# A change to a kernel

A Trainium2 kernel in Tile. Each change is traced through the code before it is run; then its result is given, and at the end why.

## The inputs

From the reference program:

~~~python
D_MODEL = 1024
BATCH = 1
SEQ = 1024
DEPTH = 2
HEAD_DIM = 64
NSA_HEADS = 8
NSA_KV_HEADS = 2
CMP_LEN = 32
CMP_STRIDE = 16
SEL_LEN = 64
SEL_TOPK = 16
NSA_WINDOW = 512
SWA_HEADS = 8
SWA_KV_HEADS = 2
SWA_WINDOW = 128
Q_BLOCK = 128
MLSTM_HEADS = 4
MLSTM_QK_DIM = 128
MLSTM_V_DIM = 256
MLSTM_CHUNK = 64
CONV_WIDTH = 4
FFN_HIDDEN = -(-8 * D_MODEL // (3 * 256)) * 256
RMS_EPS = 1e-6
NEG_INF = -1e30
FORCE_SCORE = 1e9
NSA_REP = NSA_HEADS // NSA_KV_HEADS
SWA_REP = SWA_HEADS // SWA_KV_HEADS
AB_SPLITS = (NSA_HEADS * HEAD_DIM,) + (NSA_KV_HEADS * HEAD_DIM,) * 6 + (NSA_HEADS * 3, SWA_HEADS * HEAD_DIM, SWA_KV_HEADS * HEAD_DIM, SWA_KV_HEADS * HEAD_DIM)
AB_IN = sum(AB_SPLITS)
AB_MIX = (NSA_HEADS + SWA_HEADS) * HEAD_DIM
C_SPLITS = (2 * MLSTM_HEADS * MLSTM_QK_DIM, MLSTM_HEADS * MLSTM_V_DIM, MLSTM_HEADS * MLSTM_V_DIM, MLSTM_HEADS, MLSTM_HEADS)
C_IN = sum(C_SPLITS)
C_MIX = MLSTM_HEADS * MLSTM_V_DIM
kernel_name = 'nsa_swasink_mlstm_hybrid'
~~~

The reference program's inputs, by name, type and shape:

~~~text
x: float32 [1, 1024, 1024]
norm_mix: float32 [2, 1024]
norm_ffn: float32 [2, 1024]
ffn_w_gate: float32 [2, 1024, 2816]
ffn_w_up: float32 [2, 1024, 2816]
ffn_w_down: float32 [2, 2816, 1024]
ab_w_in: float32 [1, 1024, 2072]
ab_gate_bias: float32 [1, 24]
nsa_pos_k: float32 [1, 32, 64]
nsa_pos_v: float32 [1, 32, 64]
nsa_cmp_k_w1: float32 [1, 2048, 64]
nsa_cmp_k_w2: float32 [1, 64, 64]
nsa_cmp_v_w1: float32 [1, 2048, 64]
nsa_cmp_v_w2: float32 [1, 64, 64]
swa_sinks: float32 [1, 8]
ab_w_out: float32 [1, 1024, 1024]
c_w_in: float32 [1, 1024, 3080]
c_conv_w: float32 [1, 4, 1024]
c_conv_b: float32 [1, 1024]
c_igate_bias: float32 [1, 4]
c_fgate_bias: float32 [1, 4]
c_w_out: float32 [1, 1024, 1024]
final_norm: float32 [1024]
~~~

## The kernel

This version passes the check below. Parts that the changes do not touch are left out, as marked.

~~~python
import numpy as np
import concourse.bass as bass
import concourse.tile as tile
from concourse import mybir
from concourse.masks import make_identity
from itertools import chain
F32 = mybir.dt.float32
F32R = mybir.dt.float32r
AF = mybir.ActivationFunctionType
OP = mybir.AluOpType
AX = mybir.AxisListType
PSUM = bass.MemoryType.PSUM
D, T, P, H5 = 1024, 1024, 128, 512
NC = D // P
FFN = 2816
NEG = -1e30
EPS = 1e-6
ORDER = (3, 2, 1, 0)
PAGES = {"x": 16, "h": 16, "k": 20, "w": 12, "q": 8}
PAGE = 520
OX = (("k", "k"), ("k", "q"), ("k", "x"), ("k", "x"))
class Net:
    def __init__(self, tc, a, out):
        self.tc, self.nc, self.a, self.out = tc, tc.nc, a, out
        self.attn = False
    def page(self, tag, name, dt=F32, w=H5):
        n = PAGES[tag]
        t = self.pg.tile([P, 2 * PAGE if tag == "x" else PAGE], dt, name=name, tag=tag, bufs=n)
        return t[:, :w]
    def pair(self, tag, name):
        if tag == "x":
            t = self.page("x", name, F32R, w=2 * H5)
            return t[:, :H5], t[:, H5:]
        return self.page(tag, name, F32R), self.page(tag, name, F32R)
    def acc(self, name="acc"):
        if self.attn == "sinks":
            return self.ps.tile([P, H5], F32, name=name, tag="pb", bufs=3)
        if self.attn:
            return self.ps.tile([P, H5], F32, name=name, tag="pa", bufs=2)
        return self.ps.tile([P, H5], F32, name=name, tag="acc", bufs=3)
    def tmp_ps(self, name="tp"):
        if self.attn:
            return self.ps.tile([P, H5], F32, name=name, tag="T", bufs=2)
        return self.ps.tile([P, H5], F32, name=name, tag="tp", bufs=3)
    def setup(self, ctx):
        tc, nc = self.tc, self.nc
        self.cst = ctx.enter_context(tc.tile_pool(name="cst", bufs=1))
        self.wp = ctx.enter_context(tc.tile_pool(name="wp", bufs=2))
        self.pg = ctx.enter_context(tc.tile_pool(name="pg", bufs=1))
        self.sm = ctx.enter_context(tc.tile_pool(name="sm", bufs=4))
        self.ps = ctx.enter_context(tc.tile_pool(name="ps", bufs=4, space=PSUM))
        self.dr = ctx.enter_context(tc.tile_pool(name="dr", bufs=1, space=bass.MemoryType.DRAM))
    def consts(self):
        nc, a = self.nc, self.a
        self.ident = self.cst.tile([P, P], F32, name="ident")
        make_identity(nc, self.ident)
        self.identr = self.cst.tile([P, P], F32R, name="identr")
        nc.vector.tensor_copy(self.identr, self.ident)
        self.ones = self.cst.tile([P, P], F32, name="ones")
        nc.vector.memset(self.ones, 1.0)
        self.eps = self.cst.tile([P, 1], F32, name="eps")
# ... lines 62 to 64 left out
        rows = self.wp.tile([80, P], F32, name="vrows", tag="vrows", bufs=1)
        at = 0
# ... lines 67 to 73 left out
        self.vec = self.cst.tile([P, 80], F32, name="vec")
        nc.vector.tensor_copy(self.vec, p[:, :80])
    @staticmethod
    def flat(ap):
        n = 1
        for s in ap.shape:
            n *= s
        return bass.AP(tensor=ap.tensor, offset=ap.offset, ap=[[1, n]])
    def v(self, name, i):
        c = self.col[name] + i
        return self.vec[:, c:c + 1]
    def hi_copy(self, out, in_, eng="pool"):
        nc = self.nc
        if eng == "pool":
            nc.gpsimd.tensor_scalar(out, in_, 1.0, 0.0, op0=OP.mult, op1=OP.add)
        elif eng == "act":
            nc.scalar.copy(out, in_)
        else:
            nc.vector.tensor_copy(out, in_)
    def lo_sub(self, out, in_, hi):
        self.nc.vector.tensor_tensor(out, in_, hi.bitcast(F32), op=OP.subtract)
    def parts(self, x, tag, eng):
        hi, lo = self.pair(tag, "hi")
        self.hi_copy(hi, x, eng)
        self.lo_sub(lo, x, hi)
        return hi, lo
    def load_w(self, src, kc, width=256):
        nc = self.nc
        st = self.wp.tile([P, 8, 256], F32, name="ws", tag="ws")
        nc.sync.dma_start(st[:, :kc, :width], src.rearrange("(k p) n -> p k n", p=P))
        return [st[:, :kc, i:min(i + P, width)] for i in range(0, width, P)]
    def split_w(self, st, pool=False):
        nc = self.nc
        kc, n = st.shape[1], st.shape[2]
        w = self.wp.tile([P, 2, 8, P], F32R, name="whl", tag="whl")
        hi, lo = w[:, 0, :kc, :n], w[:, 1, :kc, :n]
        if pool:
            self.hi_copy(hi, st, "pool")
            nc.gpsimd.tensor_tensor(lo, st, hi.bitcast(F32), op=OP.subtract)
        else:
            self.w_i = getattr(self, "w_i", 0) + 1
            self.hi_copy(hi, st, "act" if self.w_i % 2 else "pool")
            self.lo_sub(lo, st, hi)
        return w
    def product(self, ps, w, xs, start=True, stop=True):
        nc = self.nc
        n = len(xs)
        for k, (xh, xl) in enumerate(xs):
            nc.tensor.matmul(ps, w[:, 0, k], xh, start=(start and k == 0), stop=False)
            nc.tensor.matmul(ps, w[:, 0, k], xl, start=False, stop=False)
            nc.tensor.matmul(ps, w[:, 1, k], xh, start=False, stop=(stop and k == n - 1))
    def product_steps(self, ps, w, xs):
        for k in range(0, len(xs), 2):
            for i in (k, k + 1):
                xh, xl = xs[i]
                self.nc.tensor.matmul(ps, w[:, 0, i], xh, start=i == 0, stop=False)
                self.nc.tensor.matmul(ps, w[:, 0, i], xl, start=False, stop=False)
                self.nc.tensor.matmul(ps, w[:, 1, i], xh, start=False, stop=i == len(xs) - 1)
            if k + 2 < len(xs):
                yield
    def load_narrow(self, cols, width):
        nc = self.nc
        st = self.wp.tile([P, 8, 256], F32, name="ws", tag="ws")
        nc.vector.memset(st[:, :, :width], 0.0)
        for src, c in cols:
            nc.sync.dma_start(st[:, :, c:c + src.shape[1]], src.rearrange("(k p) n -> p k n", p=P))
        w = self.wp.tile([P, 2, 8, P], F32R, name="whl", tag="whl")
        hi = w[:, 0, :, 0:width]
        self.hi_copy(hi, st[:, :, :width], "act")
        self.lo_sub(w[:, 0, :, width:2 * width], st[:, :, :width], hi)
        return w[:, 0, :, 0:2 * width]
    def narrow(self, w, hf, out, n, page):
        nc = self.nc
        width = w.shape[2] // 2
        ps = self.tmp_ps()
        for k, (xh, xl) in enumerate(self.xs[hf]):
            nc.tensor.matmul(ps[:2 * width], w[:, k], xh, start=k == 0, stop=False)
            nc.tensor.matmul(ps[:2 * width], w[:, k], xl, start=False, stop=k == NC - 1)
        rb = self.rb(hf)
        nc.vector.tensor_tensor(page, ps[width:width + n], rb[width:width + n], op=OP.mult)
        nc.vector.tensor_tensor(out, ps[:n], rb[:n], op=OP.mult)
        nc.vector.tensor_add(out, out, page)
    def norm_begin(self):
        self.xs = [[None] * NC for _ in range(2)]
        self.sq = [None, None]
    def rsqrt(self, out, ss):
        nc = self.nc
        nc.vector.tensor_scalar(ss, ss, 1.0 / D, EPS, op0=OP.mult, op1=OP.add)
        nc.scalar.activation(out, ss, AF.Ln)
        nc.scalar.activation(out, out, AF.Exp, scale=-0.5)
        nc.vector.tensor_mul(ss, ss, out)
        nc.vector.scalar_tensor_tensor(ss, ss, -0.5, out, op0=OP.mult, op1=OP.mult)
        nc.vector.scalar_tensor_tensor(out, ss, 1.5, out, op0=OP.add, op1=OP.mult)
    def norm_chunk(self, h, hf, c, gname, gi):
        self.norm_parts(h, hf, c, gname, gi)
        self.square(h, hf)
    def norm_parts(self, h, hf, c, gname, gi):
        nc = self.nc
        g = self.v(gname, gi * NC + c)
        xh, xl = self.pair("x", "xh")
        nc.gpsimd.tensor_scalar(xh, h, g, 0.0, op0=OP.mult, op1=OP.add)
        nc.vector.scalar_tensor_tensor(xl, h, g, xh.bitcast(F32), op0=OP.mult, op1=OP.subtract)
        self.xs[hf][c] = (xh, xl)
    def square(self, h, hf):
        nc = self.nc
        if self.sq[hf] is None:
            self.sq[hf] = self.cst.tile([P, H5], F32, name="sqa", tag=f"rb{hf}", bufs=1)
            nc.scalar.activation(self.sq[hf], h, AF.Square)
        else:
            t = self.page("w", "sqt")
            nc.scalar.activation(t, h, AF.Square)
            nc.vector.tensor_add(self.sq[hf], self.sq[hf], t)
    def norm_end(self):
        self.rbs = [None, None]
    def rb(self, hf):
        if self.rbs[hf] is None:
            nc = self.nc
            p = self.ps.tile([P, H5], F32, name="nrm", tag="ts", bufs=3)
            nc.tensor.matmul(p, self.ones, self.sq[hf], start=True, stop=True)
            m = self.page("w", "rm", w=H5)
            nc.vector.tensor_scalar(m, p, 1.0 / D, EPS, op0=OP.mult, op1=OP.add)
            r0 = self.page("w", "r0", w=H5)
            nc.scalar.activation(r0, m, AF.Ln)
            nc.scalar.activation(r0, r0, AF.Exp, scale=-0.5)
            nc.vector.tensor_mul(m, m, r0)
            nc.vector.scalar_tensor_tensor(m, m, -0.5, r0, op0=OP.mult, op1=OP.mult)
            rb = self.rbs[hf] = self.cst.tile([P, H5], F32, name="rb", tag=f"rb{hf}", bufs=1)
            nc.vector.scalar_tensor_tensor(rb, m, 1.5, r0, op0=OP.add, op1=OP.mult)
        return self.rbs[hf]
    def times_r(self, out, ps, hf, scale=1.0):
        nc = self.nc
        if scale == 1.0:
            nc.vector.tensor_tensor(out, ps, self.rb(hf), op=OP.mult)
        else:
            nc.vector.scalar_tensor_tensor(out, ps, scale, self.rb(hf), op0=OP.mult, op1=OP.mult)
    def loads(self):
        nc, a = self.nc, self.a
        x = a["x"].rearrange("b t d -> (b t) d")
        self.xt = {}
        def load(hf, i):
            for j in range(4):
                t = self.xt[hf, i, j] = self.page("k", "xt", w=H5)
                nc.sync.dma_start(t, x[hf * H5 + j * P:hf * H5 + (j + 1) * P, i * H5:(i + 1) * H5])
        load(0, 0)
        self.consts()
        st = self.wp.tile([P, 8, 256], F32, name="ws", tag="ws")
        self.w_first = [st[:, :, i * P:(i + 1) * P] for i in range(2)]
        for i in range(2):
            if i:
                load(0, 1)
            nc.sync.dma_start(self.w_first[i], a["ab_w_in"][0][:, 1816 + i * P:1944 + i * P].rearrange("(k p) n -> p k n", p=P))
        load(1, 0)
        load(1, 1)
    def begin(self):
        nc, xt = self.nc, self.xt
        self.spill = self.dr.tile([NC, P, T], F32, name="spill")
        self.xs = [[None] * NC for _ in range(2)]
        self.rbs = []
        for hf in range(2):
            ss = self.sm.tile([P, 4, 2], F32, name="ss", bufs=1)
            for c in range(NC):
                p = self.tmp_ps()
                for j in range(4):
                    nc.tensor.transpose(p[:, j * P:(j + 1) * P], xt[hf, c // 4, j][:, c % 4 * P:(c % 4 + 1) * P], self.ident)
                h = self.page("h", "h0")
                self.hi_copy(h, p, ("act", "act", "dve")[c % 3])
                nc.sync.dma_start(self.spill[c][:, hf * H5:(hf + 1) * H5], h)
                self.norm_parts(h, hf, c, "nm", 0)
            for j in range(4):
                for i in range(2):
                    nc.scalar.activation(self.page("w", "sqx", w=H5), xt[hf, i, j], AF.Square, accum_out=ss[:, j, i:i + 1])
            r = self.sm.tile([P, 2, 4], F32, name="r1", bufs=1)
            nc.vector.tensor_add(r[:, 0], ss[:, :, 0], ss[:, :, 1])
            self.rsqrt(r[:, 1], r[:, 0])
            dg = self.page("w", "dg", w=H5)
            nc.vector.tensor_tensor(dg.rearrange("p (j t) -> p j t", j=4), self.ident[:, None, :].to_broadcast([P, 4, P]),
                                    r[:, 1, :, None].to_broadcast([P, 4, P]), op=OP.mult)
            p = self.tmp_ps()
            nc.tensor.matmul(p, self.ones, dg, start=True, stop=True)
            rb = self.cst.tile([P, H5], F32, name="rb", tag=f"rb{hf}", bufs=1)
            nc.scalar.copy(rb, p)
            self.rbs.append(rb)
    def attn_consts(self):
        nc, a = self.nc, self.a
        mk = self.at.tile([P, 13, P], F32, name="mk")
        self.mks, self.mkw = mk[:, 0:8], mk[:, 8:13]
        nc.vector.memset(mk, 0.0)
        for m in (self.mks[:, 7], self.mkw[:, 4]):
            nc.gpsimd.affine_select(m, m, [[-1, P]], OP.is_ge, NEG, base=0, channel_multiplier=1)
        nc.gpsimd.affine_select(self.mkw[:, 0], self.mkw[:, 0], [[1, P]], OP.is_gt, NEG, base=0, channel_multiplier=-1)
        self.mkc = self.at.tile([P, 120], F32, name="mkc")
        nc.vector.memset(self.mkc, 0.0)
        nc.gpsimd.affine_select(self.mkc, self.mkc, [[-16, 120]], OP.is_ge, NEG, base=56 * 16 - 31, channel_multiplier=1)
        self.sink = self.at.tile([P, 2, 8], F32, name="sink")
        s = a["swa_sinks"]
        nc.sync.dma_start(self.sink[:, 0], bass.AP(tensor=s.tensor, offset=s.offset, ap=[[0, P], [1, 8]]))
        nc.vector.tensor_scalar(self.sink[:, 1], self.sink[:, 0], -1.0, None, op0=OP.mult)
        self.gbias = self.at.tile([24, 1], F32, name="gbias")
        nc.sync.dma_start(self.gbias, self.flat(a["ab_gate_bias"]).rearrange("(p o) -> p o", o=1))
        self.ig = self.at.tile([P, 8, 24], F32, name="ig")
    def build_k(self, kf, br, hf):
        nc = self.nc
        for g in range(2):
            k = self.page("h" if br < 2 else "k", "K", F32R)
            s, o = slice(64 * g, 64 * g + 64), slice(64 - 64 * g, 128 - 64 * g)
            self.hi_copy(k[s], kf[s], "act")
            self.lo_sub(k[o], kf[s], k[s])
            self.K[br, g, hf] = k
    def build_v(self, vf, br, hf):
        nc = self.nc
        p = self.tmp_ps()
        for j in range(4):
            nc.tensor.transpose(p[:, j * P:(j + 1) * P], vf[:, j * P:(j + 1) * P], self.ident)
        pv = p.rearrange("p (j g d) -> p j g d", j=4, g=2)
        for g in range(2):
            vt = self.page("h" if br < 2 else "k", "V", F32R)
            vv = vt.rearrange("p (j h d) -> p j h d", j=4, h=2)
            nc.scalar.copy(vv[:, :, 0], pv[:, :, g])
            nc.vector.tensor_tensor(vv[:, :, 1], pv[:, :, g], vv[:, :, 0].bitcast(F32), op=OP.subtract)
            self.V[br, g, hf] = vt
    def ab_in(self):
        nc, a = self.nc, self.a
        w_in = a["ab_w_in"][0]
        self.K, self.V = {}, {}
        self.qs = self.dr.tile([2, 2, H5, T], F32, name="qs")
        self.kvs = {}
        QA, KC, VC, KS, VS, KW, VW, G, QB, KB, VB = (0, 512, 640, 768, 896, 1024, 1152, 1280, 1304, 1816, 1944)
        def q_tile(kind, mt):
            def f(ps, hf):
                q = self.page("w", "qf")
                self.times_r(q, ps, hf, 0.125)
                qh, ql = self.parts(q, "w", "act")
                for i, t in enumerate((qh, ql)):
                    nc.sync.dma_start(self.qs[kind, i, mt * P:(mt + 1) * P, hf * H5:(hf + 1) * H5], t.bitcast(F32))
            return f
        def k_tile(br):
            def f(ps, hf):
                kf = self.page("w", "kf")
                self.times_r(kf, ps, hf)
                self.build_k(kf, br, hf)
            return f
        def v_tile(br):
            def f(ps, hf):
                vf = self.page("w", "vf")
                self.times_r(vf, ps, hf)
                self.build_v(vf, br, hf)
            return f
        def c_tile(kv):
            def f(ps, hf):
                if hf == 0:
                    self.kvs[kv] = self.at.tile([P, 1040], F32, name="kvs", bufs=1)
                for g in range(2):
                    s = slice(64 * g, 64 * g + 64)
                    for q in range(2):
                        nc.vector.tensor_tensor(self.kvs[kv][64 * q:64 * q + 64, g * H5 + hf * 256:g * H5 + (hf + 1) * 256],
                                                ps[s, q::2], self.rb(hf)[s, q::2], op=OP.mult)
                if hf:
                    self.compress(kv)
            return f
        def g_part():
            w = self.load_narrow([(w_in[:, G:G + 24], 0)], 32)
            for hf in range(2):
                z = self.page("w", "gz")[0:24]
                self.narrow(w, hf, z, 24, self.page("w", "gz2")[0:24])
                nc.vector.tensor_scalar(z, z, self.gbias, -1.0, op0=OP.add, op1=OP.mult)
                nc.vector.tensor_scalar(z, z, 88.0, None, op0=OP.min)
                nc.scalar.activation(z, z, AF.Exp)
                p = self.tmp_ps()
                for j in range(4):
                    nc.tensor.transpose(p[:, j * 24:j * 24 + 24], z[:, j * P:(j + 1) * P], self.ident[:24, :24])
                nc.vector.tensor_scalar(self.ig[:, hf * 4:hf * 4 + 4].rearrange("p a b -> p (a b)"), p[:, :96],
                                        1.0, None, op0=OP.add)
                yield
        def part(c0, fs):
            ws = self.w_first if c0 == KB else self.load_w(w_in[:, c0:c0 + 256], NC)
            order = [(0, 0), (1, 0), (0, 1), (1, 1)] if c0 == KB else [(0, 0), (0, 1), (1, 0), (1, 1)]
            sw = {}
            for i, hf in order:
                if i not in sw:
                    sw[i] = self.split_w(ws[i])
                ps = self.acc()
                yield from self.product_steps(ps, sw[i], self.xs[hf])
                fs[i](ps, hf)
                yield
        first = [(KB, [k_tile(2), v_tile(2)]), (QB, [q_tile(1, 0), q_tile(1, 1)]),
                 (QB + 256, [q_tile(1, 2), q_tile(1, 3)])]
        second = [(KC, [c_tile(0), c_tile(1)]), (KS, [k_tile(0), v_tile(0)]), (KW, [k_tile(1), v_tile(1)]),
                  (QA, [q_tile(0, 0), q_tile(0, 1)])]
        third = [(QA + 256, [q_tile(0, 2), q_tile(0, 3)])]
        first, second, third = [[part(*x) for x in xs] for xs in (first, second, third)]
        return chain(*first), chain(*second, g_part()), chain(*third)
    def log_sigmoid(self, out, z):
        nc = self.nc
        n = z.shape[0]
        t = self.page("w", "lst")[0:n, 0:z.shape[1]]
        nc.vector.scalar_tensor_tensor(t, z, -1.0, z, op0=OP.mult, op1=OP.min)
        nc.scalar.activation(t, t, AF.Exp)
        nc.scalar.activation(t, t, AF.Ln, bias=1.0)
        nc.vector.scalar_tensor_tensor(out, z, 0.0, t, op0=OP.min, op1=OP.subtract)
    def compress(self, kv):
        nc, a = self.nc, self.a
        nb = 63
        w1 = [self.page("k", "cw1", w=H5).rearrange("p (i e) -> p i e", e=64) for _ in range(2)]
        for i in range(2):
            nc.sync.dma_start(w1[i], a["nsa_cmp_k_w1" if kv == 0 else "nsa_cmp_v_w1"][0][1024 * i:1024 * i + 1024]
                              .rearrange("(i q) e -> q i e", q=P))
        w1 = [w1[i // 8][:, i % 8] for i in range(16)]
        w2 = self.at.tile([64, 64], F32, name="cw2", tag=f"cw2{kv}")
        nc.sync.dma_start(w2, a["nsa_cmp_k_w2" if kv == 0 else "nsa_cmp_v_w2"][0])
        pos = self.page("w", "pos")[0:16, 0:P]
        nc.sync.dma_start(pos, a["nsa_pos_k" if kv == 0 else "nsa_pos_v"][0].rearrange("(i q) d -> i (q d)", q=2))
        pp = self.tmp_ps()
        nc.tensor.transpose(pp[:, :16], pos, self.ident[:16, :16])
        kvs = self.kvs[kv]
        nc.vector.tensor_copy(kvs[:, 1024:1040], pp[:, :16])
        ps = self.tmp_ps()
        for i in range(16):
            nc.tensor.matmul(ps[:64, :129], w1[i], kvs[:, i:i + 1025:8], start=(i == 0), stop=(i == 15))
        bias = self.at.tile([64, 1], F32, name="cbias", tag=f"cbias{kv}")
        nc.vector.tensor_copy(bias, ps[:64, 128:129])
        s = self.page("w", "cs", w=P)[0:64]
        nc.scalar.activation(s, ps[:64, :P], AF.Silu, bias=bias)
        po = self.tmp_ps()
        if kv == 0:
            nc.tensor.matmul(po[:64, :P], w2, s, start=True, stop=True)
        for g in range(2):
            if kv == 0:
                c = slice(64 * g, 64 * g + nb)
                k = self.at.tile([P, 64], F32R, name=f"kc{g}")
                nc.vector.memset(k.bitcast(F32), 0.0)
                nc.scalar.copy(k[0:64, :nb], po[:64, c])
                nc.vector.tensor_tensor(k[64:128, :nb], po[:64, c], k[0:64, :nb].bitcast(F32), op=OP.subtract)
                self.Kc[g] = k
            else:
                c = slice(64 * g, 64 * g + 64)
                nc.tensor.matmul(po[:nb, c], s[:, 64 * g:64 * g + nb], w2, start=True, stop=True)
                vt = self.at.tile([P, P], F32R, name=f"vtc{g}")
                nc.vector.memset(vt.bitcast(F32), 0.0)
                nc.scalar.copy(vt[:nb, 0:64], po[:nb, c])
                nc.vector.tensor_tensor(vt[:nb, 64:128], po[:nb, c], vt[:nb, 0:64].bitcast(F32), op=OP.subtract)
                self.Vc[g] = vt
    def load_q(self, kind, g, n):
        nc = self.nc
        qa, qb = self.pair("q", "qa")
        for i, t in enumerate((qa, qb)):
            src = self.qs[kind, i, 256 * g:256 * g + 256, n * P:(n + 1) * P].rearrange("(r d) q -> d r q", d=64)
            for k in range(2):
                self.last_q = nc.sync.dma_start(t[64 * k:64 * k + 64].bitcast(F32).rearrange("d (r q) -> d r q", r=4), src)
        return qa, qb
    def key_parts(self, br, g, lo, hi):
        out, at = [], 0
        while lo <= hi:
            hf = lo // 4
            e = min(hi, hf * 4 + 3)
            out.append((self.K[br, g, hf][:, (lo % 4) * P:(e % 4 + 1) * P], at))
            at += (e - lo + 1) * P
            lo = e + 1
        return out
    def units(self, kind, g, n):
        def vals(br, first):
            return [self.V[br, g, j // 4][:, (j % 4) * P:(j % 4 + 1) * P] for j in range(first, n + 1)]
        mks, mkw = (m.rearrange("p a b -> p (a b)") for m in (self.mks, self.mkw))
        if kind == 0:
# ... lines 437 to 441 left out
        first = max(0, n - 1)
        w = (n + 1 - first) * P
        return [(3, self.key_parts(2, g, first, n), w, self.mkw[:, 0:5:4] if n else self.mkw[:, 4], vals(2, first))]
    def pinned(self, ins):
        return self.tc.keep_in_program_order(ins)
    def scores(self, q, unit, g, n):
        nc = self.nc
        br, parts, w, mask, _ = unit
        qa, qb = q
        st = self.sm.tile([P, 4, 4], F32, name="st", bufs=6)
        es = []
        two = br < 3 and n >= 4
        def tile():
            if two:
                return self.ps.tile([P, 2 * H5], F32, name="S", bufs=2)
            return self.ps.tile([P, H5], F32, name="S1", bufs=3)
        def products(p, at, r):
            for k, c in parts:
                for i, qq in enumerate((qa, qb)):
                    nc.tensor.matmul(p[:, at + c:at + c + k.shape[1]], qq[:, r * P:(r + 1) * P], k,
                                     start=i == 0, stop=i == 1, skip_group_check=True)
# ... lines 463 to 479 left out
        at = max(0, n - 4) * P if br == 2 and two else 0
# ... lines 481 to 510 left out
    def weights(self, unit, g, n, st, es):
# ... lines 512 to 525 left out
        for r in range(4):
            nc.gpsimd.tensor_scalar(es[r][:, :w], es[r][:, :w], f[:, r:r + 1], 0.0, op0=OP.mult, op1=OP.add)
    def values(self, unit, es, po, first, last):
        nc = self.nc
        br, _, w, _, vals = unit
        n = min(P, w)
        late = None
        def products(j, v, eh, el):
            self.pinned(nc.tensor.matmul(po, v[:n], eh[:n], start=first and j == 0, stop=False))
            self.pinned(nc.tensor.matmul(po, v[:n], el[:n], start=False, stop=last and j == len(vals) - 1))
# ... lines 536 to 549 left out
    def outputs(self, kind, g, n, po):
# ... lines 551 to 559 left out
        for i in range(2):
            nc.sync.dma_start(self.os[i, r0:r0 + 256, n * P:(n + 1) * P].rearrange("(r d) q -> d r q", d=64),
                              o[64 * i:64 * i + 64].bitcast(F32).rearrange("d (r q) -> d r q", r=4))
    def blocks(self, todo):
        work, pos = [], []
        for i, b in enumerate(todo):
            sizes = [1, b[2] + 1, min(b[2], 4) + 1] if b[0] == 0 else [min(b[2], 1) + 1]
            for k, size in enumerate(sizes):
                work.append((b, k, k == len(sizes) - 1))
                pos.append((i + sum(sizes[:k]) / sum(sizes), size / sum(sizes)))
        pos += [(len(todo) + i, 1) for i in range(2)]
        qs, done, late = {}, [], None
        def ahead(i):
            if i < len(todo):
                qs[todo[i]] = self.load_q(*todo[i])
        ahead(0)
        ahead(1)
        for i in range(len(work) + 2):
            tiles, sc = iter(()), iter(())
            per = 1
            if i > 1:
                b, k, last = work[i - 2]
                unit = done[i - 2][2]
                if k == 0:
                    po = self.acc("po")
                tiles = self.values(unit, done[i - 2][1], po, k == 0, last)
                per = -(-len(unit[4]) // 4)
            if i < len(work):
                b, j, _ = work[i]
                if j == 0:
                    ahead(todo.index(b) + 2)
                    us = self.units(*b)
                sc = self.scores(qs[b], us[j], b[1], b[2])
            if 0 < i <= len(work):
                st, es, u = done[i - 1]
                self.weights(u, work[i - 1][0][1], work[i - 1][0][2], st, es)
            res, end = None, None
            self.attn = "sinks" if pos[i][0] < 24 else "nsa"
            for r in range(5):
                res = next(sc, res)
                if r == 0 and late:
                    late()
                    late = None
                for k in range(per):
                    x = next(tiles, None)
                    if callable(x):
                        end = x
                    yield pos[i][0] + pos[i][1] * (r * per + k + 1) / (5 * per)
            for x in tiles:
                if callable(x):
                    end = x
            for res in sc:
                pass
            if i < len(work):
                done.append((*res, us[j]))
            if end:
                def late(end=end, args=work[i - 2][0], po=po, last=work[i - 2][2]):
                    end()
                    if last:
                        self.outputs(*args, po)
        late()
    def mixer_ab(self):
        nc, tc = self.nc, self.tc
        self.Kc, self.Vc = {}, {}
        self.attn = "sinks"
        with tc.tile_pool(name="at", bufs=1) as self.at:
            self.attn_consts()
            self.os = self.dr.tile([2, 1024, T], F32, name="os")
            first, second, third = self.ab_in()
            for _ in first:
                pass
            self.h = [[None] * NC for _ in range(2)]
            todo = [(1, g, n) for n in range(8) for g in range(2)]
            todo += [(0, 0, n) for n in range(4)] + [(0, 1, n) for n in range(4)]
            todo += [(0, g, n) for n in range(4, 8) for g in range(2)]
            def squares(steps):
                for done in steps:
                    if done:
                        if done[0] == 0:
                            self.norm_begin()
                        self.square(self.h[0][done[0]], 0)
                    yield
            beside = [(0.0, 0.0, 15.5, 74, second), (15.5, 15.5, 17.9, 16, third),
                      (18.0, 18.6, 26.4, 32, self.ab_out(range(4, 8), (0, 1))),
                      (26.9, 27.8, 31.0, 16, squares(self.ab_out(range(0, 4), (0,)))),
                      (31.8, 32.4, 33.9, 8, self.ab_out(range(0, 2), (1,)))]
            done = [0] * len(beside)
            for at in self.blocks(todo):
                for i, (load, start, end, steps, gen) in enumerate(beside):
                    want = max(steps * (at - start) / (end - start), at >= load)
                    while done[i] < want and next(gen, self) is not self:
                        done[i] += 1
            for _ in chain(*(x[4] for x in beside)):
                pass
            last = self.ab_out(range(2, 4), (1,))
            next(last)
            for c in range(NC):
                self.norm_parts(self.h[0][c], 0, c, "nf", 0)
            for step in last:
                if step:
                    self.norm_chunk(self.h[1][step[0]], 1, step[0], "nf", 0)
        self.attn = False
        self.norm_end()
    def ab_out(self, chunks, hfs):
        nc = self.nc
        w_out = self.a["ab_w_out"][0]
        c0, n = chunks[0], len(chunks)
        xs = {hf: [] for hf in hfs}
        for hf in hfs:
            for c in chunks:
                t = self.page("x", "oh", F32R, w=2 * H5)
                with self.behind():
                    nc.sync.dma_start(t.bitcast(F32).rearrange("p (i t) -> p i t", i=2),
                                      self.os[:, c * P:(c + 1) * P, hf * H5:(hf + 1) * H5].rearrange("i p t -> p i t"))
                xs[hf].append((t[:, :H5], t[:, H5:]))
        yield
        for c2 in range(4):
            ws = self.load_w(w_out[P * c0:P * (c0 + n), c2 * 256:(c2 + 1) * 256], n)
            for i in range(2):
                c = c2 * 2 + i
                w = self.split_w(ws[i])
                for hf in hfs:
                    if c0 == 4:
                        h = self.h[hf][c] = self.page("k", "h")
                        with self.behind():
                            nc.sync.dma_start(h, self.spill[c][:, hf * H5:(hf + 1) * H5])
                    h = self.h[hf][c]
                    ps = self.acc()
                    yield from self.product_steps(ps, w, xs[hf])
                    nc.vector.tensor_add(h, h, ps)
                    yield c, hf
    def behind(self):
        return self.tc.issue_after(self.last_q.ins)
    def mix_out(self, w_out, layer, xs):
        nc = self.nc
        self.norm_begin()
        self.h = [[None] * NC for _ in range(2)]
        for c2 in range(4):
            ws = self.load_w(w_out[:, c2 * 256:(c2 + 1) * 256], NC)
            for i, w in enumerate(ws):
                c = c2 * 2 + i
                w = self.split_w(w)
                for hf in range(2):
                    h = self.page("h", "h")
                    nc.sync.dma_start(h, self.spill[c][:, hf * H5:(hf + 1) * H5])
                    ps = self.acc()
                    self.product(ps, w, xs[hf])
                    nc.vector.tensor_add(h, h, ps)
                    self.h[hf][c] = h
                    self.norm_chunk(h, hf, c, "nf", layer)
        self.norm_end()
    def ffn(self, layer, last):
        nc, a = self.nc, self.a
        wg, wu, wd = (a[f"ffn_w_{n}"][layer] for n in ("gate", "up", "down"))
        xs = self.xs
        self.hg = {}
        groups = [(i, min(i + 4, 22)) for i in range(0, 22, 4)] if last else [(max(i, 0), i + 4) for i in range(-2, 22, 4)]
        for c0, c1 in groups:
            hid = {}
            for m in range(c0, c1, 2):
                wgs = self.load_w(wg[:, m * P:(m + 2) * P], NC)
                wus = self.load_w(wu[:, m * P:(m + 2) * P], NC)
                for i in range(2):
                    wgi, wui = self.split_w(wgs[i]), self.split_w(wus[i])
                    for hf in range(2):
                        pg = self.acc("pg")
                        self.product(pg, wgi, xs[hf])
                        self.rb(hf)
                        pu = self.acc("pu")
                        self.product(pu, wui, xs[hf])
                        g = self.page("w", "g")
                        self.times_r(g, pg, hf)
                        silu = nc.scalar.activation(g, g, AF.Silu)
                        u = self.page("w", "u")
                        self.times_r(u, pu, hf)
                        nc.vector.tensor_mul(u, g, u)
                        hid[m + i, hf] = self.parts(u, "k" if last else "h", "pool")
            final = c1 == 22
            if final and last:
                with self.tc.issue_after(silu.ins):
                    nc.scalar.preload_act_table_set("natural_log_exp_and_others")
                self.finish(wd, c0, hid)
                return
            if final:
                self.norm_begin()
            for c2 in range(4):
                ws = self.load_w(wd[c0 * P:c1 * P, c2 * 256:(c2 + 1) * 256], c1 - c0)
                for i, w in enumerate(ws):
                    c = c2 * 2 + i
                    w = self.split_w(w)
                    for hf in range(2):
                        ps = self.acc()
                        self.product(ps, w, [hid[k, hf] for k in range(c0, c1)])
                        h = self.h[hf][c]
                        nc.vector.tensor_add(h, h, ps)
                        if final:
                            nc.sync.dma_start(self.spill[c][:, hf * H5:(hf + 1) * H5], h)
                            self.norm_chunk(h, hf, c, "nm", layer + 1)
            if last and c1 == 20:
                self.transpose_h()
        self.norm_end()
    def transpose_h(self):
        nc = self.nc
# ... lines 763 to 775 left out
    def finish(self, wd, c0, hid):
        nc = self.nc
        st = self.wp.tile([P, 8, 256], F32, name="ws", tag="ws").rearrange("p (k a) b -> p k (a b)", k=2)
        nc.sync.dma_start(st, wd[c0 * P:(c0 + 2) * P, :].rearrange("(k p) n -> p k n", p=P))
        ws = []
        for k in range(2):
            w = self.wp.tile([P, 2, 8, P], F32R, name="whl", tag="whl").rearrange("p i k n -> p i (k n)")
            self.hi_copy(w[:, 0], st[:, k], "act" if k else "pool")
            self.lo_sub(w[:, 1], st[:, k], w[:, 0])
            ws.append(w)
        for n in range(8):
            hf, s = n // 4, slice(n % 4 * P, (n % 4 + 1) * P)
            ss = self.sm.tile([P, 4], F32, name="fs", bufs=2)
            for i in range(2):
                d = slice(i * H5, (i + 1) * H5)
                p = self.acc("fin")
                for k in range(2):
                    xh, xl = hid[c0 + k, hf]
                    nc.tensor.matmul(p, xh[:, s], ws[k][:, 0, d], start=k == 0, stop=False)
                    nc.tensor.matmul(p, xl[:, s], ws[k][:, 0, d], start=False, stop=False)
                    nc.tensor.matmul(p, xh[:, s], ws[k][:, 1, d], start=False, stop=k == 1)
                h = self.ht[n, i]
                nc.vector.tensor_add(h, h, p)
                nc.scalar.activation(self.page("w", "sqf"), h, AF.Square, accum_out=ss[:, i:i + 1])
            nc.vector.tensor_add(ss[:, 2:3], ss[:, 0:1], ss[:, 1:2])
            self.rsqrt(ss[:, 3:4], ss[:, 2:3])
            for i in range(2):
                h = self.ht[n, i]
                if i or n == 7:
                    nc.vector.scalar_tensor_tensor(h, h, ss[:, 3:4], self.fin[i], op0=OP.mult, op1=OP.mult)
                else:
                    nc.scalar.activation(h, h, AF.Copy, scale=ss[:, 3:4])
                    nc.gpsimd.tensor_tensor(h, h, self.fin[i], op=OP.mult)
                nc.sync.dma_start(self.out[0, n * P:(n + 1) * P, i * H5:(i + 1) * H5], h)
    def mixer_c(self):
        with self.tc.tile_pool(name="ml", bufs=1) as self.ml:
            self.c_body()
        self.mix_out(self.a["c_w_out"][0], 1, self.ox)
    def c_gates(self):
# ... lines 815 to 817 left out
        ml = lambda shape, name: self.ml.tile(shape, F32, name=name)
        bias = ml([32, 2], "gb")
# ... lines 820 to 825 left out
        for hf in range(2):
# ... lines 827 to 883 left out
        self.Md = self.dr.tile([32, P], F32, name="Md")
# ... lines 885 to 905 left out
    def c_in(self, h):
        nc = self.nc
        w_in = self.a["c_w_in"][0]
        st = self.wp.tile([P, 8, 256], F32, name="ws", tag="ws")
# ... lines 910 to 956 left out
    def c_rec(self, h):
        nc = self.nc
        C = self.page("q", "C", w=257)
        for hf in range(2):
# ... lines 961 to 983 left out
            for j in range(4):
# ... lines 985 to 990 left out
                pn = self.ps.tile([P, H5], F32, name="pn", tag="ts", bufs=3)[:, :257]
                nc.tensor.matmul(pn, e[:, s], va, start=True, stop=True)
                if n:
                    pi = self.ps.tile([P, H5], F32, name="pi", tag="ts", bufs=3)[:, :257]
# ... lines 995 to 1006 left out
                den = self.sm.tile([P, 2], F32, name="den")
# ... lines 1008 to 1020 left out
    def c_og(self, h):
        nc = self.nc
        ws = self.load_w(self.a["c_w_in"][0][:, 2048 + h * 256:2048 + (h + 1) * 256], NC)
        for i in range(2):
            w = self.split_w(ws[i])
            c = 2 * h + i
            for hf in range(2):
                ps = self.acc()
                self.product(ps, w, self.xs[hf])
                og = self.page("w", "og", w=H5)
                self.times_r(og, ps, hf)
                nc.scalar.activation(og, og, AF.Sigmoid)
                o = self.o[c, hf]
                tag = OX[h][hf]
                nc.vector.tensor_mul(og, o, og)
                self.ox[hf][c] = self.parts(og, tag, "pool")
                yield
    def run(self):
        from contextlib import ExitStack
        with ExitStack() as ctx:
            self.setup(ctx)
            self.loads()
            self.begin()
            self.mixer_ab()
            self.ffn(0, False)
            self.mixer_c()
            self.ffn(1, True)
_INS = ["x", "norm_mix", "norm_ffn", "ffn_w_gate", "ffn_w_up", "ffn_w_down", "ab_w_in", "ab_gate_bias", "nsa_pos_k",
        "nsa_pos_v", "nsa_cmp_k_w1", "nsa_cmp_k_w2", "nsa_cmp_v_w1", "nsa_cmp_v_w2", "swa_sinks", "ab_w_out", "c_w_in",
        "c_conv_w", "c_conv_b", "c_igate_bias", "c_fgate_bias", "c_w_out", "final_norm"]
def kernel(**inputs):
    import concourse.bacc as bacc
    from concourse.bass_utils import run_bass_kernel_spmd
    nc = bacc.Bacc("TRN2", target_bir_lowering=False, num_devices=1, dynamic_dma_scratch_size=2048)
    arrays, args = {}, {}
    for name in _INS:
        x = np.ascontiguousarray(inputs[name])
        arrays[f"in_{name}"] = x
        args[name] = nc.dram_tensor(f"in_{name}", x.shape, mybir.dt.from_np(x.dtype), kind="ExternalInput").ap()
    out = nc.dram_tensor("out", (1, T, D), F32, kind="ExternalOutput").ap()
    with tile.TileContext(nc, auto_bufs=True) as tc:
        Net(tc, args, out).run()
    r = run_bass_kernel_spmd(nc, [arrays], core_ids=[0])
    return r.results[0]["out"]
~~~

## The check

Each version is built for the chip and then run in the instruction-level simulator with its race detector on. The run must end, and the outputs must be finite and agree with the reference within bounds. A version can fail by a data race, a semaphore race, a deadlock, NaN or inf, wrong values, a read of memory that it has not written, or a refusal by the build. The simulator fills memory that was never written with NaN and refuses most reads of bytes that still belong to an earlier tile. Tile gives a tile its slot at its first write; tiles of one tag take their slots in the order in which the code first writes them, while other ready work may be reordered; a deadlock over slots is found when the kernel is built. The race detector takes semaphore waits and drains, with what follows from them, as order. Queue order serves between TensorE's matmuls and transposes, except in the row-tile case below; on another engine it does not order a compute instruction's write after an earlier compute instruction's read, whatever the distance. It also counts as data races, when nothing orders them, two engines on one PSUM bank and 32-partition quadrant, reads included; two matmuls from different row tiles of one tiling mode into one bank and quadrant; and two Pool instructions in which different Q7 cores both read or both write the same 16 partitions, the cores being counted from each operand's start partition. A wait on an engine's compute instruction covers its earlier compute instructions. Most reads of SBUF or PSUM bytes last written under another tensor's name are refused, padding included.

## Change 1, to the kernel above

~~~diff
--- before.py
+++ after.py
@@ -188,7 +188,7 @@
     def rb(self, hf):
         if self.rbs[hf] is None:
             nc = self.nc
-            p = self.ps.tile([P, H5], F32, name="nrm", tag="ts", bufs=3)
+            p = self.acc("nrm") if self.attn else self.ps.tile([P, H5], F32, name="nrm", tag="ts", bufs=3)
             nc.tensor.matmul(p, self.ones, self.sq[hf], start=True, stop=True)
             m = self.page("w", "rm", w=H5)
             nc.vector.tensor_scalar(m, p, 1.0 / D, EPS, op0=OP.mult, op1=OP.add)
@@ -355,13 +355,12 @@
                 yield from self.product_steps(ps, sw[i], self.xs[hf])
                 fs[i](ps, hf)
                 yield
-        first = [(KB, [k_tile(2), v_tile(2)]), (QB, [q_tile(1, 0), q_tile(1, 1)]),
-                 (QB + 256, [q_tile(1, 2), q_tile(1, 3)])]
-        second = [(KC, [c_tile(0), c_tile(1)]), (KS, [k_tile(0), v_tile(0)]), (KW, [k_tile(1), v_tile(1)]),
-                  (QA, [q_tile(0, 0), q_tile(0, 1)])]
+        first = [(KB, [k_tile(2), v_tile(2)]), (QB, [q_tile(1, 0), q_tile(1, 1)])]
+        second = [(QB + 256, [q_tile(1, 2), q_tile(1, 3)]), (KC, [c_tile(0), c_tile(1)]),
+                  (KS, [k_tile(0), v_tile(0)]), (KW, [k_tile(1), v_tile(1)]), (QA, [q_tile(0, 0), q_tile(0, 1)])]
         third = [(QA + 256, [q_tile(0, 2), q_tile(0, 3)])]
         first, second, third = [[part(*x) for x in xs] for xs in (first, second, third)]
-        return chain(*first), chain(*second, g_part()), chain(*third)
+        return chain(first[0], g_part(), first[1]), chain(*second), chain(*third)
     def log_sigmoid(self, out, z):
         nc = self.nc
         n = z.shape[0]
@@ -629,7 +628,7 @@
             for _ in first:
                 pass
             self.h = [[None] * NC for _ in range(2)]
-            todo = [(1, g, n) for n in range(8) for g in range(2)]
+            todo = [(1, g, n) for g in range(2) for n in range(8)]
             todo += [(0, 0, n) for n in range(4)] + [(0, 1, n) for n in range(4)]
             todo += [(0, g, n) for n in range(4, 8) for g in range(2)]
             def squares(steps):
@@ -637,12 +636,19 @@
                     if done:
                         if done[0] == 0:
                             self.norm_begin()
+                            self.norm_end()
                         self.square(self.h[0][done[0]], 0)
                     yield
-            beside = [(0.0, 0.0, 15.5, 74, second), (15.5, 15.5, 17.9, 16, third),
+                self.rb(0)
+                yield
+            def parts():
+                for c in range(NC):
+                    self.norm_parts(self.h[0][c], 0, c, "nf", 0)
+                    yield
+            beside = [(0.0, 0.0, 15.5, 80, second), (15.5, 15.5, 17.9, 16, third),
                       (18.0, 18.6, 26.4, 32, self.ab_out(range(4, 8), (0, 1))),
-                      (26.9, 27.8, 31.0, 16, squares(self.ab_out(range(0, 4), (0,)))),
-                      (31.8, 32.4, 33.9, 8, self.ab_out(range(0, 2), (1,)))]
+                      (26.9, 27.8, 31.0, 17, squares(self.ab_out(range(0, 4), (0,)))),
+                      (31.8, 32.4, 33.9, 9, self.ab_out(range(0, 2), (1,))), (32.4, 32.4, 33.9, 8, parts())]
             done = [0] * len(beside)
             for at in self.blocks(todo):
                 for i, (load, start, end, steps, gen) in enumerate(beside):
@@ -651,15 +657,15 @@
                         done[i] += 1
             for _ in chain(*(x[4] for x in beside)):
                 pass
+            self.attn = False
             last = self.ab_out(range(2, 4), (1,))
             next(last)
-            for c in range(NC):
-                self.norm_parts(self.h[0][c], 0, c, "nf", 0)
+            head = self.ffn_head()
+            next(head)
             for step in last:
                 if step:
                     self.norm_chunk(self.h[1][step[0]], 1, step[0], "nf", 0)
-        self.attn = False
-        self.norm_end()
+            next(head)
     def ab_out(self, chunks, hfs):
         nc = self.nc
         w_out = self.a["ab_w_out"][0]
@@ -708,7 +714,27 @@
                     self.h[hf][c] = h
                     self.norm_chunk(h, hf, c, "nf", layer)
         self.norm_end()
-    def ffn(self, layer, last):
+    def gated(self, wg, wu, hf, tag):
+        nc = self.nc
+        pg = self.acc("pg")
+        self.product(pg, wg, self.xs[hf])
+        self.rb(hf)
+        pu = self.acc("pu")
+        self.product(pu, wu, self.xs[hf])
+        g = self.page("w", "g")
+        self.times_r(g, pg, hf)
+        self.silu = nc.scalar.activation(g, g, AF.Silu)
+        u = self.page("w", "u")
+        self.times_r(u, pu, hf)
+        nc.vector.tensor_mul(u, g, u)
+        return self.parts(u, tag, "pool")
+    def ffn_head(self):
+        self.head = {}
+        for i in range(2):
+            w = [self.split_w(self.load_w(self.a[f"ffn_w_{n}"][0][:, i * P:(i + 1) * P], NC, P)[0]) for n in ("gate", "up")]
+            self.head[i, 0] = self.gated(*w, 0, "h")
+            yield
+    def ffn(self, layer, last, head=()):
         nc, a = self.nc, self.a
         wg, wu, wd = (a[f"ffn_w_{n}"][layer] for n in ("gate", "up", "down"))
         xs = self.xs
@@ -722,21 +748,13 @@
                 for i in range(2):
                     wgi, wui = self.split_w(wgs[i]), self.split_w(wus[i])
                     for hf in range(2):
-                        pg = self.acc("pg")
-                        self.product(pg, wgi, xs[hf])
-                        self.rb(hf)
-                        pu = self.acc("pu")
-                        self.product(pu, wui, xs[hf])
-                        g = self.page("w", "g")
-                        self.times_r(g, pg, hf)
-                        silu = nc.scalar.activation(g, g, AF.Silu)
-                        u = self.page("w", "u")
-                        self.times_r(u, pu, hf)
-                        nc.vector.tensor_mul(u, g, u)
-                        hid[m + i, hf] = self.parts(u, "k" if last else "h", "pool")
+                        if (m + i, hf) in head:
+                            hid[m + i, hf] = head[m + i, hf]
+                        else:
+                            hid[m + i, hf] = self.gated(wgi, wui, hf, "k" if last else "h")
             final = c1 == 22
             if final and last:
-                with self.tc.issue_after(silu.ins):
+                with self.tc.issue_after(self.silu.ins):
                     nc.scalar.preload_act_table_set("natural_log_exp_and_others")
                 self.finish(wd, c0, hid)
                 return
@@ -1042,7 +1060,7 @@
             self.loads()
             self.begin()
             self.mixer_ab()
-            self.ffn(0, False)
+            self.ffn(0, False, self.head)
             self.mixer_c()
             self.ffn(1, True)
 _INS = ["x", "norm_mix", "norm_ffn", "ffn_w_gate", "ffn_w_up", "ffn_w_down", "ab_w_in", "ab_gate_bias", "nsa_pos_k",
~~~

### Trace

1. The diff, hunk by hunk.
 - `rb`: the PSUM tile `nrm` comes from `self.acc` while `self.attn` is set (tag `pb` or `pa`), otherwise from `ts`.
 - `ab_in`: part `QB + 256` moves from `first` to the head of `second`; `g_part()` moves from the end of `second` into `first`. Touches DRAM `qs`, tags `ws`, `whl`, `T`, `w`.
 - `todo`: the 16 window blocks go g-major instead of n-major.
 - `squares`, `parts`, `beside`: `norm_end` is called early, `rb(0)` becomes a side step, `norm_parts` of half 0 becomes a side generator; counts 74→80, 16→17, 8→9.
 - tail of `mixer_ab`: `attn = False` earlier; `ffn_head` is interleaved.
 - `gated`, `ffn_head`, `ffn(head)`, `run`: the gate/up code is factored out and two results are made early, on tags `h`, `acc`, `whl`, `ws`, `w`.

2. `rb` under attention. The call comes from `squares` after its last `ab_out` step, so the side product has already been added to `h` and no side accumulator is open. `self.attn` is "nsa" there, tag `pa`, 2 buffers: one open `po`, one free. Steps of `squares`: 1 load + 8 chunks × 2 = 17, then `rb(0)` as the 18th. `want = 17*(at-27.8)/3.2` exceeds 17 only when at > 31.0, and it is not capped, so the step comes just after 31.0. The next `ab_out` is loaded at 31.8. No two side generators hold `pa` together. The `rb0` slot: `sqa` is read by the matmul, and `rb` is first written after that read, so the single buffer can turn over. Closed.

3. `norm_end` early. It drops the old `rbs` at about 28. Users of the old rows are `second` and `third`, paced to finish by 17.9. Nothing later calls `times_r` with them. `rbs` becomes `[rb0, None]`, and `gated` makes `rb(1)` later. Closed.

4. `g_part` in `first`. It needs `gbias` and `ig`, both made in `attn_consts` beforehand; `self.rbs`, made in `begin`; and `self.xs`. `ws` has 2 slots: `w_first` holds one, `load_narrow` takes the other, and QB waits for a release by finished copies. `ident[:24, :24]` and the operands are those of the earlier place. Closed.

5. `qs` rows for the window blocks. `load_q(1, g, n)` reads rows `256 * g:256 * g + 256`, which are `mt` 0, 1 for g=0 and `mt` 2, 3 for g=1. QB (`mt` 0, 1) is still in `first`, so `ahead(0)` and `ahead(1)`, blocks (1,0,0) and (1,0,1), find written rows. Block (1,1,0) is todo[8]; its load is issued by `ahead(todo.index(b) + 2)` at the start of block 6, at = 6.0. Is `QB + 256` finished by then?
 A part has 4 (tile, half) items. `product_steps` over 8 chunks yields at k=0, 2, 4, so 3 times, and `fs[i](ps, hf)` runs in the 4th step: 16 steps per part. Step 16 runs once `80 * at / 15.5 > 15`, at > 2.91. That is before 6.0, so the order holds.

6. The same question for the blocks of kind 0. todo[16] is (0, 0, 0). Its load is issued by `ahead(14 + 2)` at the start of iteration 14. Each window block is one unit: `sizes = [min(b[2], 1) + 1]`, so `pos[i] = (i, 1)` for i < 16. The last yield of iteration 13 is 13 + 1·5/5 = 14.0; the consumer then advances `second`, and iteration 14 issues the load.
 Its source is `self.qs[kind, i, 256 * g:256 * g + 256, n * P:(n + 1) * P]`, that is rows 0 to 255, columns 0 to 127 of kind 0. Rows 128 to 255 are written by `q_tile(0, 1)` with hf = 0, the third item of part QA.

7. Where QA stands in `second`. The new order is QB+256 (steps 1–16), KC (17–32), KS (33–48), KW (49–64), QA (65–80). The items of QA finish as: (0, hf 0) at step 68, (0, hf 1) at 72, (1, hf 0) at 76, (1, hf 1) at 80. At at = 14.0, `want = 80 * 14.0 / 15.5` = 72.26, so `while done[i] < want` stops with done = 73. Step 76 is run only when want > 75, at > 14.53. So the DMA that writes rows 128–255 of `qs[0, i]` comes later in program order than the load for todo[16].

8. Check against the earlier version. There, QA was the fourth part, steps 49–64, and the constant was 74 although the generators give 64 + 2 = 66 steps. At 14.0 the pace was 74·14/15.5 = 66.8, so all 64 steps of QA had run. The slack of the old constant plus one part fewer ahead kept the order; the count of 80 is exact and one more part stands before QA. The disagreement of 74 with 66 is thus explained, and the margin is gone.

9. Can Tile repair it? It tracks dependencies from the order in which the code issues accesses. A read issued before the write becomes a write-after-read edge, so the later store must wait for the load. The load therefore sees rows of the DRAM tile `qs` that no instruction has written. `qs` is a single tile with no earlier writer for kind 0, `mt` 1. Both DMAs `last_q` for each of `qa` and `qb` have the fault: half of the four heads (r = 2, 3) in block (0, 0, 0). The next load, todo[17] = (0, 0, 1), is issued at 15.0, want = 77.4, done = 78, past step 76, so columns 128–255 of half 0 are written. Only todo[16] is hit, on every schedule.

10. K, V and compressed keys for kind 0. `units` for block 16 is called at at = 16.0, when `second` is exhausted (at > 15.31 runs step 80). Closed.

11. `parts()` starts at 32.4, after the half 0 sums of `squares` (finished just past 31.0), so `self.h[0][c]` is final and `self.xs` is the fresh list. `x` pages: 8 for half 0, 2 for the tail's `oh`, up to 8 for half 1; the 17th waits for `oh`, released by the product of chunk 7, which depends on no later page. No cycle appears in the printed lines.

12. `ffn_head`. `load_w(..., NC, P)` gives one slice `[P, 8, 128]`; `split_w` fills two `whl` slots; `xs[0]` is full after the drain. `hid` takes 4 `h` pages, once K and V of branches 0 and 1 are no longer read. Index `i` matches `m + i` with m = 0 in the group (0, 2). `self.silu` is set before the preload. Closed.

13. Weighing. The tail and the FFN rearrangement hold in the printed lines. The fault of steps 6 to 9 is certain: the query load of the first NSA block reads never-written DRAM bytes. That memory holds NaN in the simulator, so NaN on the way is the neighbouring symptom; the read itself comes first. The forecast is a refusal for a read of unwritten memory.

Verdict before the run: it reads memory that it has not written, or goes out of bounds (chance of passing: 5 in 100).

### Result

The version produced NaN or inf.

~~~text
NonfiniteError: qs_393 has 16384 nan elements, 50%
~~~

## Trying a fix

Steps 6 to 9 found it: `qs_393` is DRAM `qs`, and 16384 of one load's 64 × 4 × 128 elements, 50%, are the unwritten heads r = 2, 3. QA must finish before 14.0; exchanging QA and KW supplies that without changing the pace.

~~~diff
--- before.py
+++ after.py
@@ -358,5 +358,5 @@
         first = [(KB, [k_tile(2), v_tile(2)]), (QB, [q_tile(1, 0), q_tile(1, 1)])]
         second = [(QB + 256, [q_tile(1, 2), q_tile(1, 3)]), (KC, [c_tile(0), c_tile(1)]),
-                  (KS, [k_tile(0), v_tile(0)]), (KW, [k_tile(1), v_tile(1)]), (QA, [q_tile(0, 0), q_tile(0, 1)])]
+                  (KS, [k_tile(0), v_tile(0)]), (QA, [q_tile(0, 0), q_tile(0, 1)]), (KW, [k_tile(1), v_tile(1)])]
         third = [(QA + 256, [q_tile(0, 2), q_tile(0, 3)])]
         first, second, third = [[part(*x) for x in xs] for xs in (first, second, third)]
~~~

QA now takes steps 49 to 64, and 73 steps have run at 14.0, so the load of todo[16] follows every store it needs. KW takes 65 to 80 and ends by 15.5, before `units` reads its keys at 16.0. Pages of tag `h` keep their order. `third` still ends before the load of todo[20] at 18.0. The remaining risk is a later fault in the rearranged tail that the NaN hid. Chance of passing: 85 in 100.

The patched version passed the check.

The pass confirms that placing QA before KW cures the fault; the patched version was not run on a chip. The change is kept, and KW ends later, at the 15.4 yield, still before 16.0. "QA must finish before 14.0" asks too much: the load needs only the stores of the two half 0 items, now at steps 52 and 60; half 1 is first read by todo[24]. Which keys `units` takes for kind 0 stands in left-out lines; its call at 16.0 is printed.

## Why change 1 failed

The rule that decides is Tile's: a load issued before a store is ordered before it, so no later dependency can supply the missing bytes. Before the change, nothing but the pacing protected the load: QA stood fourth, and 74·14/15.5 = 66.8 covered its 64 steps.

A chip would be harmed: the load takes whatever DRAM held, so those queries would be wrong (not run).

The trace in hindsight. The forecast found the real fault but named another symptom. Steps 6, 7 and 9 decided it, and their numbers hold when recounted, as do 66 and 66.8 in step 8. Step 8 is false where it counts "The slack of the old constant" among what kept the order: with a constant of 66, 66·14/15.5 = 59.6 would have run 60 steps by 14.0, and the last store that the load needs stood at step 60. QA's place alone was enough. Step 13 is false in its symptom: "The forecast is a refusal for a read of unwritten memory". The simulator reported NaN instead. The runs bear out the answer of step 9: Tile does not repair the order. The trace named no second fault, and the patched version showed none.

To carry over. When generator work that writes bytes which other code reads is reordered or its pacing constants change, compute the step count at each consumer's issue point and compare it with the step that issues the store, since Tile orders accesses as the code issues them.
